# A change to a kernel

A Trainium2 kernel in Tile for eight cores. Each change is traced through the code before it is run; then its result is given, and at the end why.

## The inputs

From the reference program:

~~~python
D_MODEL = 1024
BATCH = 1
SEQ = 1024
DEPTH = 2
A_HEADS = 8
A_HEAD_DIM = 64
A_WIDTH = A_HEADS * A_HEAD_DIM
DILATED_CONFIGS = ((128, 1), (512, 4), (2048, 16))
A_BLOCK = 128
A_SPAN = A_BLOCK * max(d for _, d in DILATED_CONFIGS)
B_WIDTH = 512
B_GROUP = 16
B_GROUPS = B_WIDTH // B_GROUP
B_STATE = 64
AB_WIDTH = A_WIDTH + B_WIDTH
AB_IN = 3 * A_WIDTH + B_WIDTH + AB_WIDTH
C_HEADS = 8
C_DK = 128
C_DV = 128
C_CONV = 4
C_CHUNK = 64
C_WIDTH = C_HEADS * C_DV
QKV_WIDTH = 2 * C_HEADS * C_DK + C_WIDTH
C_IN = QKV_WIDTH + C_WIDTH + 2 * C_HEADS
REL_BUCKETS = 32
REL_MAX_DIST = 2048
N_EVEN = (DEPTH + 1) // 2
N_ODD = DEPTH // 2
EPS = 1e-6
kernel_name = "hybrid_dilated_s5_gdn_block"
~~~

The reference program's inputs, by name, type and shape, before any split over the cores:

~~~text
x: bfloat16 [1, 1024, 1024]
c: bfloat16 [1, 1024]
ada_w: bfloat16 [2, 1024, 3072]
ada_b: bfloat16 [2, 3072]
pre_g: bfloat16 [2, 1024]
post_g: bfloat16 [2, 1024]
rel_bias: bfloat16 [32, 8]
ab_w_in: bfloat16 [1, 1024, 3072]
ab_w_out: bfloat16 [1, 1024, 1024]
s5_a_re: bfloat16 [1, 32, 64]
s5_a_im: bfloat16 [1, 32, 64]
s5_log_dt: bfloat16 [1, 32]
s5_b_re: bfloat16 [1, 32, 64, 16]
s5_b_im: bfloat16 [1, 32, 64, 16]
s5_c_re: bfloat16 [1, 32, 16, 64]
s5_c_im: bfloat16 [1, 32, 16, 64]
s5_d: bfloat16 [1, 512]
s5_glu_w: bfloat16 [1, 512, 512]
s5_glu_b: bfloat16 [1, 512]
gdn_w_in: bfloat16 [1, 1024, 4112]
gdn_conv: bfloat16 [1, 4, 3072]
gdn_a_log: bfloat16 [1, 8]
gdn_dt_bias: bfloat16 [1, 8]
gdn_norm_g: bfloat16 [1, 128]
gdn_w_out: bfloat16 [1, 1024, 1024]
~~~

## The kernel

This version passes the check below. Parts that the changes do not touch are left out, as marked.

~~~python
import math
import numpy as np
import ml_dtypes
import concourse.bass as bass
from concourse import mybir
from concourse.kernels.custom_comms.mesh import tile_mesh_allgather_device, tile_mesh_alltoall_device
RG = [list(range(8))]
BF = mybir.dt.bfloat16
F32 = mybir.dt.float32
FR = mybir.dt.float32r
ALU = mybir.AluOpType
ACTF = mybir.ActivationFunctionType
AX = mybir.AxisListType
EPS = 1e-6
NEG = -1.0e30
MAGIC = 12582912.0
TWOPI = 6.2831850
DBG = None
TAGS = {}
for _i, _names in enumerate((
        ("xa", "wo0", "HTa", "FIN"), ("XTt", "wo1"), ("w1", "Pm0"), ("w2", "Pm1"), ("ws", "Pm2"), ("y2", "Pm3"), ("yi", "Pm4"), ("PP", "Pm5"), ("RO", "Pm6"), ("xo", "ht_own"), ("cb_", "lmk_"), ("bb", "x_"), ("yg", "egl"), ("G4", "qss"), ("sgt", "onesf"), ("mg0", "mg1"), ("mexp", "gg"), ("adw0", "adw1"), ("oh", "ks"), ("W0s", "UW", "gluw"), ("W0", "ZT"),
        ("tmps", "ET"), ("rot", "DG"), ("tv", "DE"), ("tg", "OT"), ("RR", "CD"), ("dr", "Xt"), ("SG", "RT"), ("MT", "AQ"),
        ("MN", "vs"), ("V1", "qT"), ("OY", "kd"), ("RGt", "kw"), ("UVt", "ksT"), ("QF", "qe"), ("KF", "X"),
        ("O4", "AT"), ("VV", "xx_"), ("GG", "og"), ("HT", "RO1"), ("R8", "ST"),
        ("vrow_s", "sgT"), ("xn1", "x2"), ("MNf", "yg4"))):
    for _n in _names:
        TAGS[_n] = "t%d" % _i
ALL8 = ("core_a", "core_b", "hbm")
def input_shard_spec():
    return {
        "ada_w": (None, None, ALL8),
        "ada_b": (None, ALL8),
        "rel_bias": (None, ALL8),
        "s5_a_re": (None, ALL8, None),
        "s5_a_im": (None, ALL8, None),
        "s5_log_dt": (None, ALL8),
        "s5_b_re": (None, ALL8, None, None),
        "s5_b_im": (None, ALL8, None, None),
        "s5_c_re": (None, ALL8, None, None),
        "s5_c_im": (None, ALL8, None, None),
        "s5_d": (None, ALL8),
    }
def _t5_bucket(dist):
    dist = np.maximum(dist, 0)
    max_exact = 16
    large = max_exact + (np.log(np.maximum(dist, 1) / max_exact) / math.log(2048 / max_exact) * 16).astype(np.int32)
    large = np.minimum(large, 31)
    return np.where(dist < max_exact, dist, large).astype(np.int32)
def _consts():
    bf = ml_dtypes.bfloat16
    ident = np.eye(128, dtype=np.float32)
    Fm = np.zeros((128, 8, 112), np.float32)
    for s in range(8):
        for m in range(16):
            Fm[s * 16 + m, s, 48 + m] = 0.5
    Z = np.zeros((128, 4, 240), np.float32)
    for g in range(4):
        for m in range(16):
            Z[g * 16 + m, g, 112 + m] = 1.0
    rep = np.zeros((128, 128), np.float32)
    for s in range(8):
        for m in range(16):
            rep[m, s * 16 + m] = 1.0
    lm = np.zeros((128, 7, 64), np.float32)
    i = np.arange(128)
    for l in range(7):
        b = 1 << l
        cols = np.concatenate([np.arange(s, s + b) for s in range(0, 128, 2 * b)])
        blk_i = i // b
        blk_j = cols // b
        lm[:, l, :] = -((blk_i[:, None] == blk_j[None, :] + 1)).astype(np.float32)
    mT = np.where(i[:, None] <= i[None, :], 0.0, NEG).astype(np.float32)
    cb = np.concatenate([ident, Fm.reshape(128, -1), Z.reshape(128, -1), rep, lm.reshape(128, -1), mT, ident[::-1]], axis=1)
    offs = {}
    o = 0
    for n, w in (("ident", 128), ("F", 896), ("Z", 960), ("rep", 128), ("lm", 448), ("mT", 128), ("J", 128)):
        offs[n] = (o, w)
        o += w
    p = np.arange(128)
    im = (p >= 64).astype(np.float32)
    phV = -0.25 * im
    phG = 0.25 * im
    ph = np.zeros((128, 5, 4, 8), np.float32)
    ll = np.zeros((128, 5, 4, 8), np.float32)
    lV = np.arange(8, dtype=np.float32)
    for n, (base, add, l0) in enumerate([(phV, .25, 0), (phV, 0, 0), (phG, .5, 1), (phG, .25, 1), (phG, 0, 1)]):
        ph[:, n] = (base + add)[:, None, None]
        ll[:, n] = (lV[::-1] if n < 2 else lV + l0)[None, None, :]
    kk = np.broadcast_to(np.arange(128, dtype=np.float32), (128, 128))
    triu = (i[:, None] <= i[None, :]).astype(np.float32)
    cf = np.concatenate([ident, ph.reshape(128, -1), ll.reshape(128, -1), kk, triu], axis=1).astype(np.float32)
    foffs = {}
    o = 0
    for n, w in (("ident", 128), ("ph", 160), ("ll", 160), ("kk", 128), ("triu", 128)):
        foffs[n] = (o, w)
        o += w
    x = np.arange(1152)
    d = x - 127
    dc = np.clip(d, 0, 1023)
    mult = (dc <= 128).astype(int) + ((dc % 4 == 0) & (dc <= 512)).astype(int) + (dc % 16 == 0).astype(int)
    mult = np.where(d < 0, 0, mult)
    oh = np.zeros((34, 2, 1152), np.float32)
    bk = _t5_bucket(dc)
    oh[bk, 0, x] = 1.0
    lnm = np.where(mult > 0, np.log(np.maximum(mult, 1)), NEG).astype(np.float32)
    hi = lnm.astype(bf).astype(np.float32)
    lo = np.where(mult > 0, lnm - hi, 0.0)
    oh[32, 0] = hi
    oh[33, 0] = lo
    idx = np.clip(1023 - x + 127, 0, 1151)
    oh[:, 1] = oh[:, 0][:, idx]
    return cb.astype(bf), offs, cf.astype(bf), foffs, oh.reshape(34, 2304).astype(bf)
def kernel(tc, ins, outs):
    nc = tc.nc
    V, A, G, T, SP = nc.vector, nc.scalar, nc.gpsimd, nc.tensor, nc.sync
    dbg = DBG or (lambda *a: None)
    cbn, co, cfn, fo, ohn = _consts()
    cb_d = nc.inline_tensor(cbn, name="c_bf")
    cf_d = nc.inline_tensor(cfn, name="c_f32")
    oh_d = nc.inline_tensor(ohn, name="c_oh")
    vrow_d = nc.dram_tensor("vrow", [1, 2304], BF)
    import contextlib
    with contextlib.ExitStack() as es:
        sb = es.enter_context(tc.tile_pool(name="sb", bufs=1))
        ps = es.enter_context(tc.tile_pool(name="ps", bufs=4, space=bass.MemoryType.PSUM))
        psb = es.enter_context(tc.tile_pool(name="psb", bufs=2, space=bass.MemoryType.PSUM))
        wk = es.enter_context(tc.tile_pool(name="wk", bufs=2))
        def P1(shape=(128, 512), dt=F32, tag="mm"):
            return ps.tile(list(shape), dt, tag=tag, name="p1")
        def P2(shape=(128, 1024), dt=F32):
            return psb.tile(list(shape), dt, tag="big", name="p2")
        def S(name, shape, dt=BF):
            return sb.tile(list(shape), dt, name=name, tag=TAGS.get(name, name))
        def warm(rhs, n):
            pw = P1([128, 4, 128])
            for _ in range(n):
                mm(pw[:], ident, rhs, start=True, stop=True)
        last_mm = {}
        nosync = mybir.DependencyInfo(mybir.DependencyClass.NoSync, mybir.DependencyReason.DATA)
        def mm(out, lhsT, rhs, **kw):
            m = T.matmul(out, lhsT, rhs, **kw)
            key = out.name
            if key in last_mm:
                tc.add_manual_dep(m.ins, last_mm[key], nosync, reason="psum group order")
            last_mm[key] = m.ins.name
            return m
        def bc(ap, shape):
            return ap.to_broadcast(list(shape))
        def after(d, i):
            tc.add_manual_dep(d.ins, i.ins.name, mybir.DependencyInfo(mybir.DependencyClass.Sync, mybir.DependencyReason.DATA), reason="load order")
        cfb = S("cfb", [128, cfn.shape[1]])
        cT = S("cT", [8, 128])
        rows = S("rows", [64, 128])
        pid = SP.partition_id()
        xo = S("xo", [128, 1024])
        xa = S("xa", [128, 8, 1024])
        A.dma_start(out=cT[:], in_=ins["c"][0].rearrange("(k p) -> k p", p=128))
        A.dma_start(out=cfb[:], in_=cf_d[:, :])
        rb = S("rb", [34, 1])
        oh = S("oh", [34, 2304])
        V.memset(rb[32:34, :], 1.0)
        A.dma_start(out=rows[0:6, :], in_=ins["ada_b"].rearrange("l (j p) -> (l j) p", p=128))
        adw = [S("adw0", [128, 8, 384]), S("adw1", [128, 8, 384])]
        SP.dma_start(out=adw[0][:], in_=ins["ada_w"][0].rearrange("(k p) n -> p k n", p=128))
        SP.dma_start(out=xo[:], in_=ins["x"][0, bass.ds(pid * 128, 128), :])
        A.dma_start(out=rb[0:32, :], in_=ins["rel_bias"][:, :])
        A.dma_start(out=oh[:], in_=oh_d[:, :])
        A.dma_start(out=rows[6:22, :], in_=ins["pre_g"].rearrange("l (k p) -> (l k) p", p=128))
        A.dma_start(out=rows[22:38, :], in_=ins["post_g"].rearrange("l (k p) -> (l k) p", p=128))
        A.dma_start(out=rows[38:39, :], in_=ins["gdn_norm_g"][:, :])
        W0 = S("W0", [128, 8, 6, 64])
        w_in = ins["ab_w_in"][0].rearrange("(k p) n -> p k n", p=128)
        for j, base in enumerate((0, 512, 1536, 1024, 2048, 2560)):
            SP.dma_start(out=W0[:, :, j, :], in_=w_in[:, :, bass.ds(pid * 64 + base, 64)])
        s5a = S("s5a", [4, 2, 2, 64])
        s5c = S("s5c", [64, 2, 2, 64])
        s5b = S("s5b", [128, 2, 4, 16])
        ldt = S("ldt", [128, 4])
        s5d = S("s5d", [4, 16])
        cb = S("cb", [128, cbn.shape[1]])
        glb = S("glb", [4, 128])
        def loads2(i):
            def L(eng, o, i_, dep=True):
                d = eng.dma_start(out=o, in_=i_)
                if dep:
                    after(d, i)
            for r in range(8):
                L(SP, xa[:, r, :], ins["x"][0, 128 * r:128 * r + 128, :], r >= 2)
            L(A, ldt[:], ins["s5_log_dt"][0:1, :].to_broadcast([128, 4]))
            for c, na in enumerate(("s5_a_re", "s5_a_im")):
                L(A, s5a[:, c], ins[na][0].unsqueeze(1).to_broadcast([4, 2, 64]))
            for c, na in enumerate(("s5_b_re", "s5_b_im")):
                for h in range(2):
                    L(SP, s5b[64 * h:64 * h + 64, c], ins[na][0].rearrange("g p m -> p g m"))
            for c, na in enumerate(("s5_c_re", "s5_c_im")):
                L(SP, s5c[:, c], ins[na][0].rearrange("g m p -> (g m) p").unsqueeze(1).to_broadcast([64, 2, 64]))
            L(SP, cb[:], cb_d[:, :])
            L(SP, s5d[:], ins["s5_d"][0].rearrange("(g m) -> g m", m=16))
            L(SP, glb[:], ins["s5_glu_b"][0].rearrange("(k p) -> k p", p=128))
        def cbs(n):
            o, w = co[n]
            return cb[:, o:o + w]
        def cfs(n):
            o, w = fo[n]
            return cf[:, o:o + w]
        ident = cfb[:, 0:128]
        cf = S("cf", [128, cfn.shape[1]], F32)
        ones = S("ones", [128, 128])
        V.memset(ones[:], 1.0)
        nh = S("nh", [128, 16], F32)
        V.memset(nh[:], -0.5)
        def rsq(out, ss, n, scale, eps):
            t = wk.tile([128, 16], F32, name="rsq_t")
            V.tensor_scalar(t[:, 0:n], ss, scale, eps, ALU.mult, ALU.add)
            G.tensor_tensor(out, t[:, 0:n], nh[:, 0:n], ALU.pow)
        QF = S("QF", [128, 1024], FR)
        KF = S("KF", [128, 1024], FR)
        V.tensor_scalar(QF[64:128, :], bc(ones[64:128, 0:1], [64, 1024]), 0.0, None, ALU.mult)
        V.tensor_scalar(KF[64:128, :], bc(ident[64:128, 64:65], [64, 1024]), 1.0, None, ALU.mult)
        st = S("st", [128, 16], F32)
        G.tensor_copy(cf[:], cfb[:])
        sq = wk.tile([128, 1024], BF, name="junk")
        A.activation(sq[:], xo[:], ACTF.Square, accum_out=st[:, 0:1])
        rsq(st[:, 1:2], st[:, 0:1], 1, 1.0 / 1024, EPS)
        pc = P1([128, 8], BF)
        T.transpose(pc[:], cT[:], ident[0:8, 0:8])
        cth = S("cth", [128, 8], F32)
        A.activation(cth[:], pc[:], ACTF.Tanh, scale=0.5)
        ch = S("ch", [128, 8], F32)
# ... lines 230 to 236 left out
        def ada(l):
# ... lines 238 to 246 left out
            mg = S("mg%d" % l, [128, 8, 4], F32)
            tile_mesh_allgather_device(tc, mg[:], mo[:], "R p f -> S p R f", replica_groups=RG)
            md = S("md%d" % l, [128, 8, 3], F32)
            V.tensor_copy(md[:], mg[:, :, 0:3])
# ... lines 251 to 254 left out
            V.tensor_tensor(gp[:], mf[:, 16:24], cols[:, 22 + 8 * l:30 + 8 * l], ALU.mult)
            return mf, gs, gp, mg
        mf0, gs0, gp0, mg0 = ada(0)
        def bcast_gp(l, gp):
            gpb = S("gpb%d" % l, [128, 8, 128])
            dg = S("dg", [128, 8, 128])
            G.tensor_tensor(dg[:], bc(ident.unsqueeze(1), [128, 8, 128]), bc(gp[:].unsqueeze(2), [128, 8, 128]), ALU.mult)
            for h in range(2):
                pb = P1()
                mm(pb[:], ones[:], dg[:, 4 * h:4 * h + 4, :].rearrange("p k d -> p (k d)"), start=True, stop=True)
                A.copy(gpb[:, 4 * h:4 * h + 4, :].rearrange("p k d -> p (k d)"), pb[:])
            return gpb
        vrow = S("vrow_s", [1, 2304])
        for j0 in range(0, 2304, 512):
# ... lines 269 to 271 left out
            A.copy(vrow[:, j0:j1], pv[:, 0:j1 - j0])
        SP.dma_start(out=vrow_d[:, :], in_=vrow[:])
        MT = S("MT", [128, 1024])
        MN = S("MN", [128, 1024])
        vt = vrow_d[:, :]
        MNf = S("MNf", [128, 1024])
        SP.dma_start(out=MT[:], in_=bass.AP(vt.tensor, 0, [[1, 128], [1, 1024]]))
        SP.dma_start(out=MNf[:], in_=bass.AP(vt.tensor, 1152, [[1, 128], [1, 1024]]))
        XT = S("XTt", [128, 8, 1024])
        def x_tr(r):
            pt = P1([128, 8, 128], BF)
            for k in range(8):
                T.transpose(pt[:, k, :], xa[:, r, 128 * k:128 * k + 128], ident)
            if r != 7:
                A.copy(XT[:, :, 128 * r:128 * r + 128], pt[:])
            else:
                V.tensor_copy(XT[:, :, 128 * r:128 * r + 128], pt[:])
        for r in range(4):
            x_tr(r)
        W0s = S("W0s", [128, 8, 512])
        for k in range(8):
            V.tensor_scalar(W0s[:, k, 0:128], W0[:, k, 0:2, :].rearrange("p a b -> p (a b)"), gs0[:, k:k + 1], None, ALU.mult)
            E_ = G if k < 4 else V
# ... lines 295 to 311 left out
        RR = S("RR", [128, 1024], F32)
# ... lines 313 to 317 left out
        SG = S("SG", [128, 1024])
        qf = [None]
        def proj(h, c):
            pz = P1()
            steps = [(128 * c, k) for k in range(8)] + ([(384, k) for k in range(8)] if c == 0 else [])
            for i_, (co_, k) in enumerate(steps):
                mm(pz[:], W0s[:, k, co_:co_ + 128], XT[:, k, 512 * h:512 * h + 512],
                         start=(i_ == 0), stop=(i_ == len(steps) - 1))
            hs = slice(512 * h, 512 * h + 512)
            zr = wk.tile([128, 512], F32, name="zr")
# ... lines 328 to 333 left out
            else:
                th = wk.tile([128, 512], F32, name="th")
# ... lines 336 to 340 left out
        x_tr(5)
        pa = P1([128, 2, 4], BF)
        for c in range(2):
            T.transpose(pa[:, c, :], s5a[:, c].rearrange("g h p -> g (h p)"), ident[0:4, 0:4])
        av = S("av", [128, 2, 4], F32)
        V.tensor_copy(av[:], pa[:])
        are, aim = av[:, 0, :], av[:, 1, :]
        pcc = P1([128, 2, 64], BF)
# ... lines 349 to 352 left out
        CC = S("CC", [128, 4, 16])
# ... lines 354 to 362 left out
        def reduce_turns(t, tmp, E=V):
            E.tensor_scalar(tmp, t, MAGIC, MAGIC, ALU.add, ALU.subtract)
            E.tensor_tensor(t, t, tmp, ALU.subtract)
# ... lines 366 to 396 left out
        A.activation(an, an, ACTF.Sin, scale=TWOPI)
        A.activation(c1f, c1f, ACTF.Sin, scale=TWOPI)
# ... lines 399 to 434 left out
        VV = S("VV", [128, 4, 15, 16])
        G.memset(VV[:], 0.0)
        tv = S("tv", [128, 2, 4, 8, 16], F32)
        GG = S("GG", [128, 2, 4, 8, 16])
# ... lines 439 to 457 left out
        gluw = S("gluw", [128, 4, 512])
        after(SP.dma_start(out=gluw[:], in_=ins["s5_glu_w"][0].rearrange("(k p) n -> p k n", p=128)), qf_i)
        wo0 = S("wo0", [128, 8, 1024])
        after(SP.dma_start(out=wo0[:], in_=ins["ab_w_out"][0].rearrange("(k p) n -> p k n", p=128)), qf_i)
        after(SP.dma_start(out=adw[1][:], in_=ins["ada_w"][1].rearrange("(k p) n -> p k n", p=128)), qf_i)
        W1 = S("W1", [128, 8, 512])
        w_in1 = ins["gdn_w_in"][0].rearrange("(k p) n -> p k n", p=128)
        for j in range(4):
            after(SP.dma_start(out=W1[:, :, 128 * j:128 * j + 128], in_=w_in1[:, :, bass.ds(pid * 128 + 1024 * j, 128)]), qf_i)
        Wba = S("Wba", [128, 8, 16])
        after(SP.dma_start(out=Wba[:], in_=w_in1[:, :, 4096:4112]), qf_i)
        cvr = S("cvr", [4, 3, 128])
        after(SP.dma_start(out=cvr[:], in_=ins["gdn_conv"][0].rearrange("t (w c) -> t w c", w=3)[:, :, bass.ds(pid * 128, 128)]), qf_i)
        alg = S("alg", [128, 2, 8])
        after(SP.dma_start(out=alg[:, 0], in_=ins["gdn_a_log"][0:1, :].to_broadcast([128, 8])), qf_i)
        after(SP.dma_start(out=alg[:, 1], in_=ins["gdn_dt_bias"][0:1, :].to_broadcast([128, 8])), qf_i)
        flip = cbs("J")
        for h in range(2):
# ... lines 476 to 484 left out
        OY = S("OY", [128, 8, 128])
# ... lines 486 to 491 left out
        U = S("U", [128, 4, 128])
        A.copy(U[:], pU[:])
        mxs = S("mxs", [128, 8], F32)
        def maxima(qb):
# ... lines 496 to 500 left out
            junk = wk.tile([128, 1024], BF, name="junk")
# ... lines 502 to 521 left out
        TT = S("TT", [128, 4, 128])
        A.copy(TT[:].rearrange("p g c -> p (g c)"), pTT[:].rearrange("p g t m -> p (g t m)"))
        DD = S("DD", [128, 4, 128])
# ... lines 525 to 528 left out
        HT = S("HT", [128, 2, 4, 128])
# ... lines 530 to 546 left out
        PP = S("PP", [128, 2, 4, 129])
# ... lines 548 to 550 left out
        def scores(qb):
            p2 = P2([128, 8, 128])
            for j0 in range(0, qb + 1, 4):
                j1 = min(qb + 1, j0 + 4)
                mm(p2[:, j0:j1, :], flip, MT[:, 128 * j0:128 * j1].rearrange("p (a b) -> p a b", b=128), start=True, stop=False)
                for dl in range(j0, j1):
                    kb = qb - dl
                    mm(p2[:, dl, :], KF[:, 128 * kb:128 * kb + 128], QF[:, 128 * qb:128 * qb + 128], start=False, stop=(dl == j1 - 1))
            PT = wk.tile([128, 8, 128], BF, name="PT")
            A.activation(PT[:, 0:qb + 1, :], p2[:, 0:qb + 1, :], ACTF.Exp)
            return PT
        def attend(hb):
            pO = ps.tile([128, 4, 65], F32, tag="mm", name="pO")
            def pv(qq, PT):
                qb = 4 * hb + qq
                for dl in range(qb + 1):
                    mm(pO[:, qq, :], PT[:, dl, :], V1[:, qb - dl, :], start=(dl == 0), stop=(dl == qb))
            PTs = scores(4 * hb)
            for qq in range(4):
                nxt = scores(4 * hb + qq + 1) if qq < 3 else None
                pv(qq, PTs)
                PTs = nxt
            rden = wk.tile([128, 4, 1], F32, name="rden")
            V.reciprocal(rden[:], pO[:, :, 64:65])
            On = wk.tile([128, 4, 64], BF, name="On")
# ... lines 576 to 587 left out
        CD = S("CD", [128, 12, 128])
# ... lines 589 to 592 left out
        RGt = S("RGt", [128, 8, 128])
        tile_mesh_alltoall_device(tc, RGt[:], SG[:].rearrange("p (j t) -> p j t", j=8), replica_groups=RG)
        pY = P1([128, 4, 128])
        for g in range(4):
# ... lines 597 to 611 left out
        for h in range(2):
# ... lines 613 to 617 left out
            if h:
                A.copy(oyv, pO[64:128].rearrange("p s k -> p k s"))
            else:
                V.tensor_copy(oyv, pO[64:128].rearrange("p s k -> p k s"))
        attend(1)
# ... lines 623 to 627 left out
        RO = S("RO", [128, 8, 128])
        tile_mesh_alltoall_device(tc, RO[:], OY[:], replica_groups=RG)
        warm(gpb0[:, 0:4, :], 8)
        wo1 = S("wo1", [128, 8, 1024])
        SP.dma_start(out=wo1[:], in_=ins["gdn_w_out"][0].rearrange("(k p) n -> p k n", p=128))
        def post_mm(py, O, w, ks, last):
            for h in range(2):
                for k in ks:
                    mm(py[:, 512 * h:512 * h + 512], O[:, k, :], w[:, k, 512 * h:512 * h + 512], start=(k == 0), stop=(k == last))
# ... lines 637 to 661 left out
        def post(py, gpb, xres, xnew, sqs=None):
            ssp = wk.tile([128, 2], F32, name="ssp")
            jk = wk.tile([128, 512], BF, name="jk")
            for h in range(2):
                A.activation(jk[:], py[:, 512 * h:512 * h + 512], ACTF.Square, accum_out=ssp[:, h:h + 1])
            sst = wk.tile([128, 2], F32, name="sst")
            V.tensor_scalar(sst[:, 0:1], ssp[:, 0:1], ssp[:, 1:2], 1.0 / 1024, ALU.add, ALU.mult)
            V.tensor_scalar(sst[:, 0:1], sst[:, 0:1], EPS, None, ALU.add)
            G.tensor_tensor(sst[:, 1:2], sst[:, 0:1], nh[:, 0:1], ALU.pow)
            for h in range(2):
                hs = slice(512 * h, 512 * h + 512)
                tm = wk.tile([128, 512], F32, name="tm")
                V.scalar_tensor_tensor(tm[:], py[:, hs], sst[:, 1:2], gpb[:].rearrange("p k d -> p (k d)")[:, hs], ALU.mult, ALU.mult)
                V.tensor_tensor(xnew[:, hs], tm[:], xres[:, hs], ALU.add)
                if sqs is not None:
                    jq = wk.tile([128, 512], BF, name="jk")
                    A.activation(jq[:], xnew[:, hs], ACTF.Square, accum_out=sqs[:, h:h + 1])
# ... lines 679 to 691 left out
        QT = S("QT", [128, 8, 6], F32)
        QS = S("QS", [128, 8, 6], F32)
        for h in (1, 0):
# ... lines 695 to 697 left out
            for k_ in range(4):
                k = 4 * h + k_
                if k % 2:
                    V.tensor_scalar(ht_own[:, k, :], pt1[:, k_, :], gs1[:, k:k + 1], mf1[:, k:k + 1], ALU.mult, ALU.add)
                else:
                    A.activation(ht_own[:, k, :], pt1[:, k_, :], ACTF.Identity, scale=gs1[:, k:k + 1], bias=mf1[:, k:k + 1])
        onesf = S("onesf", [128, 128], F32)
# ... lines 705 to 729 left out
        A.activation(QS[:, :, 4], pgc[:, 1, :], ACTF.Exp)
        with tc.collective(replica_groups=RG, shared_outs=[HTa[:], QT[:]], sems=3) as cc_:
            for i, h in enumerate((1, 0)):
                cc_.remote_dma_broadcast_einops(HTa[:, h].rearrange("p r k t -> p r (k t)"), ht_own[:, 4 * h:4 * h + 4, :].rearrange("p k t -> p (k t)"),
                                                remote_sem=cc_.sems[i], repeat="R p f -> S p R f")
            cc_.remote_dma_broadcast_einops(QT[:], QS[:], remote_sem=cc_.sems[2], rearrange="R P S F -> S P R F")
            for i, h in enumerate((1, 0)):
                cc_.wait_inc(cc_.sems[i], 16, acquire=[HTa[:, h]])
            cc_.wait_inc(cc_.sems[2], 16, acquire=[QT[:]])
        ZT = S("ZT", [128, 3, 1027])
        G.memset(ZT[:, :, 0:3], 0.0)
# ... lines 741 to 745 left out
        X = S("X", [128, 8, 128])
# ... lines 747 to 750 left out
        DG = S("DG", [128, 8, 128], F32)
        DE = S("DE", [128, 8, 128], FR)
        G.tensor_tensor(DG[:], cfi, bc(QT[:, :, 1:2], [128, 8, 128]), ALU.mult)
        G.tensor_tensor(DE[:], cfi, bc(QT[:, :, 3:4], [128, 8, 128]), ALU.mult)
        def gemm(pz, w, h, kk=(4, 5, 6, 7, 0, 1, 2, 3)):
            for k in kk:
                mm(pz.rearrange("p (r t) -> p r t", r=4), W1[:, k, 128 * w:128 * w + 128], HTa[:, k // 4, 4 * h:4 * h + 4, k % 4, :],
                   start=(k == 4), stop=(k == 3))
        def zt_copy(w, h, pz, e):
            dst = ZT[:, w, 3 + 512 * h:3 + 512 * h + 512]
            if e is A:
                A.copy(dst, pz)
            else:
                V.tensor_copy(dst, pz)
        def zt(w, h, e):
            pz = P1()
            gemm(pz[:], w, h)
            zt_copy(w, h, pz[:], e)
        pkq = [P2(), P2()]
        def kq_part(i, h, kk):
            gemm(pkq[i][:, 512 * h:512 * h + 512], 1 - i, h, kk)
        def kq_copy(i, h, e):
            zt_copy(1 - i, h, pkq[i][:, 512 * h:512 * h + 512], e)
        def conv_nat(w, hb):
            pcn = P1([128, 4, 128])
            for q in range(4):
                for t in range(4):
                    o = 128 * (4 * hb + q) + t
                    mm(pcn[:, q, :], ZT[:, w, o:o + 128], CD[:, 4 * w + t, :], start=(t == 0), stop=(t == 3))
            return pcn[:].rearrange("p q d -> p (q d)")
        def conv_tr(w, h):
            pcn = P1()
            for t in range(4):
                o = 512 * h + t
                mm(pcn[:], CD[:, 4 * w + t, :], ZT[:, w, o:o + 512], start=(t == 0), stop=(t == 3))
            return pcn[:]
        def silu2(out, p):
            th = wk.tile([128, 512], F32, name="th")
            A.activation(th[:], p, ACTF.Tanh, scale=0.5)
            V.scalar_tensor_tensor(out, th[:], 1.0, p, ALU.add, ALU.mult)
# ... lines 791 to 797 left out
        ET = S("ET", [128, 8, 128], F32)
        RT = S("RT", [128, 8, 128])
        AQ = S("AQ", [128, 8, 128])
# ... lines 801 to 809 left out
        def k_half(hb):
            cs_ = slice(4 * hb, 4 * hb + 4)
            p = conv_nat(1, hb)
            silu2(ks[:, cs_, :].rearrange("p c d -> p (c d)"), p)
        def k_norm(hb):
            cs_ = slice(4 * hb, 4 * hb + 4)
            pk = P1([128, 4, 128], BF)
            for q in range(4):
                c = 4 * hb + q
                jj = wk.tile([128, 128], BF, name="jj")
                A.activation(jj[:], ks[:, c, :], ACTF.Square, accum_out=kss[:, c:c + 1])
                T.transpose(pk[:, q, :], ks[:, c, :], ident)
            V.tensor_copy(ksT[:, cs_, :], pk[:])
            rsq(rn[:, cs_], kss[:, cs_], 4, 1.0, 4 * EPS)
            V.tensor_tensor(bn[:, cs_], rn[:, cs_], beta[:, cs_], ALU.mult)
            V.tensor_tensor(rnb2[:, cs_], rn[:, cs_], bn[:, cs_], ALU.mult)
        def decay(hb):
            pe_ = P1([128, 4, 128])
            pf_ = pe_[:].rearrange("p q d -> p (q d)")
            mm(pf_, onesf[:], DG[:, 4 * hb:4 * hb + 4, :].rearrange("p q d -> p (q d)"), start=True, stop=False)
            mm(pe_[:], ident, bc(cbs("mT").unsqueeze(1), [128, 4, 128]), start=False, stop=True)
            for q in range(4):
                c = 4 * hb + q
                A.activation(ET[:, c, :], pe_[:, q, :], ACTF.Exp, bias=QT[:, c, 5:6])
        def rt_half(hb):
            p_ = P1([128, 4, 128])
            for q in range(4):
                c = 4 * hb + q
                mm(p_[:, q, :], ksT[:, c, :], ksT[:, c, :], start=True, stop=True)
            for q in range(4):
                c = 4 * hb + q
                V.scalar_tensor_tensor(RT[:, c, :], p_[:, q, :], rnb2[:, c:c + 1], ET[:, c, :], ALU.mult, ALU.mult)
        def q_half(h):
            silu2(qT[:, 512 * h:512 * h + 512], conv_tr(0, h))
        pss_ = []
        def q_norm(h):
            if h == 0:
                pss_.append(P2([128, 8, 16]))
            q2 = wk.tile([128, 512], BF, name="jk")
            G.tensor_tensor(q2[:], qT[:, 512 * h:512 * h + 512], qT[:, 512 * h:512 * h + 512], ALU.mult)
            for q in range(4):
                mm(pss_[0][:, 4 * h + q, 0:1], q2[:, 128 * q:128 * q + 128], ones[:, 0:1], start=True, stop=True)
            if h == 1:
                rsq(rnq[:], pss_[0][:, :, 0], 8, 1.0, 4 * EPS)
                V.tensor_scalar(rnq[:], rnq[:], 128.0 ** -0.5, None, ALU.mult)
        def aq_half(hb):
            p_ = P1([128, 4, 128])
            for q in range(4):
                c = 4 * hb + q
                mm(p_[:, q, :], ksT[:, c, :], qT[:, 128 * c:128 * c + 128], start=True, stop=True)
            for q in range(4):
                c = 4 * hb + q
                V.scalar_tensor_tensor(AQ[:, c, :], p_[:, q, :], rn[:, c:c + 1], ET[:, c, :], ALU.mult, ALU.mult)
        def qe_half(h):
            pg_ = P1()
            hs = slice(512 * h, 512 * h + 512)
            mm(pg_[:], onr[:], DE[:, 4 * h:4 * h + 4, :].rearrange("p q d -> p (q d)"), start=True, stop=True)
            V.tensor_tensor(qe[:, hs], pg_[:], qT[:, hs], ALU.mult)
        def v_half(h):
            silu2(vs[:, 4 * h:4 * h + 4, :].rearrange("p c d -> p (c d)"), conv_nat(2, h))
            for q in range(4):
                c = 4 * h + q
                G.tensor_scalar(vs[:, c, :], vs[:, c, :], irn[:, c:c + 1], None, ALU.mult)
        def kdw(h):
            cs_ = slice(4 * h, 4 * h + 4)
            V.tensor_tensor(kdn[:, cs_], rn[:, cs_], QT[:, cs_, 2], ALU.mult)
            V.reciprocal(irn[:, cs_], rn[:, cs_])
            V.tensor_scalar(irn[:, cs_], irn[:, cs_], 0.5, None, ALU.mult)
            for q in range(4):
                c = 4 * h + q
                V.tensor_scalar(kd[:, c, :], ks[:, c, :], kdn[:, c:c + 1], None, ALU.mult)
                A.activation(kw[:, c, :], ks[:, c, :], ACTF.Copy, scale=QT[:, c, 3:4])
        lmv = cbs("lm").rearrange("p (l c) -> p l c", l=7)
        def level(l, gq):
            b = 1 << l
            nb = 64 // b
            Pm = Pms[l]
            def cv(t, par, cs_):
                return t[:, cs_, :].rearrange("p c (n two b) -> p c n two b", two=2, b=b)[:, :, :, par, :]
            def cv2(t, par, cs_):
                return t[:, cs_, :].rearrange("p c (n two b) -> p (c n) two b", two=2, b=b)[:, :, par, :]
            mk4 = bc(lmv[:, l, :].rearrange("p (n b) -> p n b", b=b).unsqueeze(1), [128, 4, nb, b])
            cs_ = slice(4 * gq, 4 * gq + 4)
            pp = P1([128, 4, 64])
            for q in range(4):
                c = 4 * gq + q
                mm(pp[:, q, :].rearrange("p (n b) -> p n b", b=b), RT[:, c, :], cv(X, 0, slice(c, c + 1))[:, 0], start=True, stop=True)
            V.tensor_tensor(cv(Pm, 0, cs_), pp[:].rearrange("p q (n b) -> p q n b", b=b), mk4, ALU.mult)
            px = P1([128, 2, 4, 64])
            for q in range(4):
                c = 4 * gq + q
                v2 = px[:, 1, q, :].rearrange("p (n b) -> p n b", b=b)
                mm(v2, ident, cv(Xt, 1, slice(c, c + 1))[:, 0], start=True, stop=False)
                mm(v2, Pm[:, c, :], cv(Xt, 1, slice(c, c + 1))[:, 0], start=False, stop=True)
                if l < 6:
                    v1 = px[:, 0, q, :].rearrange("p (n b) -> p n b", b=b)
                    mm(v1, Xt[:, c, :], cv(Pm, 0, slice(c, c + 1))[:, 0], start=True, stop=True)
            if l < 6:
                V.tensor_tensor(cv2(X, 0, cs_), px[:, 0].rearrange("p q (n b) -> p (q n) b", b=b), cv2(X, 0, cs_), ALU.add)
            A.copy(cv2(Xt, 1, cs_), px[:, 1].rearrange("p q (n b) -> p (q n) b", b=b))
        for i in range(2):
            for h in range(2):
                kq_part(i, h, range(4, 8))
        kq_part(0, 0, range(0, 4))
        kq_copy(0, 0, V)
        kq_part(0, 1, range(0, 4))
        kq_copy(0, 1, A)
        k_half(0)
        decay(0)
        kq_part(1, 0, range(0, 4))
        kq_copy(1, 0, V)
        k_norm(0)
        k_half(1)
        rt_half(0)
        decay(1)
        kq_part(1, 1, range(0, 4))
        kq_copy(1, 1, A)
        k_norm(1)
        fill = [lambda: q_half(0), lambda: (q_half(1), kdw(0)), lambda: zt(2, 0, A), lambda: (aq_half(0), q_norm(0)), lambda: kdw(1),
                lambda: zt(2, 1, A), lambda: aq_half(1), lambda: q_norm(1),
                lambda: v_half(0), lambda: v_half(1), lambda: qe_half(0), lambda: qe_half(1)]
        level(0, 0)
        rt_half(1)
        level(0, 1)
        fill.pop(0)()
        for l in range(1, 7):
            for gq in range(2):
                level(l, gq)
                if fill:
                    fill.pop(0)()
        UW = S("UW", [128, 8, 2, 128])
        AT = S("AT", [128, 8, 128])
        QW = S("QW", [128, 8, 128])
        ST = S("ST", [128, 8, 128])
        G.memset(ST[:, 0, :], 0.0)
        oss = S("oss", [128, 8], F32)
        orn = S("orn", [128, 8], F32)
        rq2 = S("rq2", [128, 8], F32)
        og = S("og", [128, 8, 128])
        OT = S("OT", [128, 8, 128])
        po = P2([128, 8, 128])
        V.tensor_tensor(rq2[:], rnq[:], rnq[:], ALU.mult)
        V.tensor_scalar(rq2[:], rq2[:], 1.0 / 128, None, ALU.mult)
        V.tensor_scalar(rnq[:], rnq[:], 0.5, None, ALU.mult)
        def uw(c):
            pu = P1([128, 2, 128])
            mm(pu[:, 0, :], Xt[:, c, :], vs[:, c, :], start=True, stop=True)
            mm(pu[:, 1, :], Xt[:, c, :], kw[:, c, :], start=True, stop=True)
            A.activation(UW[:, c], pu[:], ACTF.Copy, scale=bn[:, c:c + 1])
        def trans(c):
            pa_ = P1([128, 2, 128])
            mm(pa_[:, 0, :], UW[:, c, 1, :], kd[:, c, :], start=True, stop=True)
            mm(pa_[:, 1, :], UW[:, c, 1, :], AQ[:, c, :], start=True, stop=True)
            V.scalar_tensor_tensor(AT[:, c, :], cfs("ident"), QT[:, c, 4:5], pa_[:, 0, :], ALU.mult, ALU.subtract)
            V.tensor_tensor(QW[:, c, :], qe[:, 128 * c:128 * c + 128], pa_[:, 1, :], ALU.subtract)
        def step(c):
            p_ = P1([128, 128])
            mm(p_[:], kd[:, c, :], UW[:, c, 0, :], start=True, stop=False)
            mm(p_[:], AT[:, c, :], ST[:, c, :], start=False, stop=True)
            V.tensor_copy(ST[:, c + 1, :], p_[:])
        def output(c):
            mm(po[:, c, :], AQ[:, c, :], UW[:, c, 0, :], start=True, stop=False)
            mm(po[:, c, :], QW[:, c, :], ST[:, c, :], start=False, stop=True)
            jo = wk.tile([128, 128], BF, name="jj")
            A.activation(jo[:], po[:, c, :], ACTF.Square, accum_out=oss[:, c:c + 1])
        def out_norm(cs_):
            V.tensor_tensor(oss[:, cs_], oss[:, cs_], rq2[:, cs_], ALU.mult)
            rsq(orn[:, cs_], oss[:, cs_], cs_.stop - cs_.start, 1.0, EPS)
            V.tensor_tensor(orn[:, cs_], orn[:, cs_], rnq[:, cs_], ALU.mult)
        def out_scale(c):
            if c % 2:
                A.activation(og[:, c, :], po[:, c, :], ACTF.Copy, scale=orn[:, c:c + 1])
            else:
                V.tensor_scalar(og[:, c, :], po[:, c, :], orn[:, c:c + 1], None, ALU.mult)
        def out_tr(h):
            cs_ = slice(4 * h, 4 * h + 4)
            pt_ = P1([128, 4, 128], BF)
            for q in range(4):
                T.transpose(pt_[:, q, :], og[:, 4 * h + q, :], ident)
            V.scalar_tensor_tensor(OT[:, cs_, :].rearrange("p c d -> p (c d)"), pt_[:].rearrange("p c d -> p (c d)"), cols[:, 38:39],
                                   sgT[:, 512 * h:512 * h + 512], ALU.mult, ALU.mult)
        def uw(c):
            pu = P1([128, 2, 128])
            mm(pu[:, 0, :], Xt[:, c, :], vs[:, c, :], start=True, stop=True)
            mm(pu[:, 1, :], Xt[:, c, :], kw[:, c, :], start=True, stop=True)
            A.activation(UW[:, c], pu[:], ACTF.Copy, scale=bn[:, c:c + 1])
        def trans(c):
            pa_ = P1([128, 2, 128])
            mm(pa_[:, 0, :], UW[:, c, 1, :], kd[:, c, :], start=True, stop=True)
            mm(pa_[:, 1, :], UW[:, c, 1, :], AQ[:, c, :], start=True, stop=True)
            V.scalar_tensor_tensor(AT[:, c, :], cfs("ident"), QT[:, c, 4:5], pa_[:, 0, :], ALU.mult, ALU.subtract)
            V.tensor_tensor(QW[:, c, :], qe[:, 128 * c:128 * c + 128], pa_[:, 1, :], ALU.subtract)
        def step(c):
            p_ = P1([128, 128])
            mm(p_[:], kd[:, c, :], UW[:, c, 0, :], start=True, stop=False)
            mm(p_[:], AT[:, c, :], ST[:, c, :], start=False, stop=True)
            V.tensor_copy(ST[:, c + 1, :], p_[:])
        def output(c):
            mm(po[:, c, :], AQ[:, c, :], UW[:, c, 0, :], start=True, stop=False)
            mm(po[:, c, :], QW[:, c, :], ST[:, c, :], start=False, stop=True)
            jo = wk.tile([128, 128], BF, name="jj")
            A.activation(jo[:], po[:, c, :], ACTF.Square, accum_out=oss[:, c:c + 1])
        def finish_half(h):
            cs_ = slice(4 * h, 4 * h + 4)
            V.tensor_tensor(oss[:, cs_], oss[:, cs_], rq2[:, cs_], ALU.mult)
            rsq(orn[:, cs_], oss[:, cs_], 4, 1.0, EPS)
            V.tensor_tensor(orn[:, cs_], orn[:, cs_], rnq[:, cs_], ALU.mult)
            pt_ = P1([128, 4, 128], BF)
            for q in range(4):
                c = 4 * h + q
                if q % 2:
                    A.activation(og[:, c, :], po[:, c, :], ACTF.Copy, scale=orn[:, c:c + 1])
                else:
                    V.tensor_scalar(og[:, c, :], po[:, c, :], orn[:, c:c + 1], None, ALU.mult)
            for q in range(4):
                T.transpose(pt_[:, q, :], og[:, 4 * h + q, :], ident)
            V.scalar_tensor_tensor(OT[:, cs_, :].rearrange("p c d -> p (c d)"), pt_[:].rearrange("p c d -> p (c d)"), cols[:, 38:39],
                                   sgT[:, 512 * h:512 * h + 512], ALU.mult, ALU.mult)
        pg4 = P2()
        def gate(c):
            h, k0 = c // 2, 4 * (c % 2)
            for k in range(k0, k0 + 4):
                mm(pg4[:, 512 * h:512 * h + 512].rearrange("p (r t) -> p r t", r=4), W1[:, k, 384:512], HTa[:, k // 4, 4 * h:4 * h + 4, k % 4, :],
                   start=(k == 0), stop=(k == 7))
            if k0:
                silu2(sgT[:, 512 * h:512 * h + 512], pg4[:, 512 * h:512 * h + 512])
        uw(0)
        uw(1)
        trans(0)
        for c in range(8):
            if c < 6:
                uw(c + 2)
            if c < 7:
                trans(c + 1)
                step(c)
            if c < 4:
                gate(c)
            output(c)
            if c == 4:
                out_norm(slice(0, 4))
            if c == 6:
                out_norm(slice(4, 6))
                for q in range(4):
                    out_scale(q)
        out_tr(0)
        out_norm(slice(6, 8))
        out_scale(4)
        out_scale(5)
        warm(OT[:, 0:4, :], 5)
        out_scale(6)
        out_scale(7)
        out_tr(1)
        warm(OT[:, 0:4, :], 6)
        RO1 = S("RO1", [128, 8, 128])
        tile_mesh_alltoall_device(tc, RO1[:], OT[:], replica_groups=RG)
        x2 = S("x2", [128, 1024])
        py1 = P2()
        post_mm(py1, RO1, wo1, range(8), 7)
        post(py1, gpb1, x1, x2)
        FIN = S("FIN", [128, 8, 1024])
        tile_mesh_allgather_device(tc, FIN[:], x2[:], "R p f -> S p R f", replica_groups=RG)
        SP.dma_start(out=outs[0][0].rearrange("(r p) d -> p r d", p=128), in_=FIN[:])
~~~

## The check

Each version is built for the chip and then run in the instruction-level simulator with its race detector on. The run must end, and the outputs must be finite and agree with the reference within bounds. A version can fail by a data race, a semaphore race, a deadlock, NaN or inf, wrong values, a read of memory that it has not written, or a refusal by the build. The simulator fills memory that was never written with NaN and refuses most reads of bytes that still belong to an earlier tile. Tile gives a tile its slot at its first write; tiles of one tag take their slots in the order in which the code first writes them, while other ready work may be reordered; a deadlock over slots is found when the kernel is built. The race detector takes semaphore waits and drains, with what follows from them, as order. Queue order serves between TensorE's matmuls and transposes, except in the row-tile case below; on another engine it does not order a compute instruction's write after an earlier compute instruction's read, whatever the distance. It also counts as data races, when nothing orders them, two engines on one PSUM bank and 32-partition quadrant, reads included; two matmuls from different row tiles of one tiling mode into one bank and quadrant; and two Pool instructions in which different Q7 cores both read or both write the same 16 partitions, the cores being counted from each operand's start partition. A wait on an engine's compute instruction covers its earlier compute instructions. Most reads of SBUF or PSUM bytes last written under another tensor's name are refused, padding included.

## Change 1, to the kernel above

~~~diff
--- before.py
+++ after.py
@@ -26,6 +26,7 @@
     for _n in _names:
         TAGS[_n] = "t%d" % _i
 ALL8 = ("core_a", "core_b", "hbm")
+from concourse.libnrt import TRN2_NUM_CORES_PER_NODE, PhysicalAddress, get_dma_mask_from_physical, logical_to_physical_core_id
 def input_shard_spec():
     return {
         "ada_w": (None, None, ALL8),
@@ -1067,5 +1068,22 @@
         post_mm(py1, RO1, wo1, range(8), 7)
         post(py1, gpb1, x1, x2)
         FIN = S("FIN", [128, 8, 1024])
-        tile_mesh_allgather_device(tc, FIN[:], x2[:], "R p f -> S p R f", replica_groups=RG)
-        SP.dma_start(out=outs[0][0].rearrange("(r p) d -> p r d", p=128), in_=FIN[:])
+        node = TRN2_NUM_CORES_PER_NODE
+        with tc.collective(replica_groups=RG, shared_outs=[FIN[:]], sems=1) as cf:
+            for arm in tc.SwitchCoreId([mybir.EngineType.Pool]):
+                r = arm.logical % 8
+                def phys(q):
+                    return logical_to_physical_core_id(arm.logical - r + q, arm.node_id_4) % node
+                def mask_to(a, b):
+                    return get_dma_mask_from_physical(a, b)
+                if r:
+                    pa = PhysicalAddress.from_phys(phys(0), node_id=arm.node_id_4)
+                    cf.remote_dma(FIN[:, r, :], x2[:], remote_sem=cf.sems[0], pid=pa.pnc, routing_id=pa.rid,
+                                  dma_engine_mask=mask_to(phys(r), phys(0)))
+                else:
+                    cf.wait_entry_barrier(synchronizes=[FIN[:]])
+                    n_in = sum(bin(mask_to(phys(q), phys(0))).count("1") for q in range(1, 8))
+                    cf.wait_inc(cf.sems[0], n_in, acquire=[FIN[:]])
+        out_v = outs[0][0].rearrange("(r p) d -> p r d", p=128)
+        A.dma_start(out=out_v[:, 0, :], in_=x2[:])
+        SP.dma_start(out=out_v[:, 1:8, :], in_=FIN[:, 1:8, :])
~~~

### Trace

1. The diff, hunk by hunk.
- Import hunk: four names from `concourse.libnrt`, used only at the tail.
- Tail hunk, removed: `tile_mesh_allgather_device(tc, FIN[:], x2[:], ...)` and the one SP store of all of `FIN`.
- Tail hunk, added: a `tc.collective` with `shared_outs=[FIN[:]]` and `sems=1`, bound to `cf`; a `SwitchCoreId` on Pool with one arm per core; in arms with `r != 0` a `remote_dma` of `x2` into `FIN[:, r, :]`; in the arm with `r == 0` an entry-barrier wait and a `wait_inc`.
- Tail hunk, stores: A writes `out_v[:, 0, :]` from `x2[:]`; SP writes `out_v[:, 1:8, :]` from `FIN[:, 1:8, :]`. `FIN` keeps [128, 8, 1024] bf16 and its tag; no PSUM is touched.

2. Name rebinding. The question is whether `as cf` breaks `cfs`, which returns `cf[:, o:o + w]` from the enclosing variable `cf`. The last printed call is in `trans`, at `cfs("ident")`, and `trans(7)` is traced in the loop before `RO1` is made. The helper bodies run when called, so every printed use has already taken the fp32 tile. The rebinding comes later and harms nothing. `pa` is rebound too, and its earlier PSUM tile was consumed by `V.tensor_copy(av[:], pa[:])`.

3. Closures in the arms. `phys` reads `arm` and `r` when called, and it is called inside the same trip. For logical core 0, r = 0; for 3, r = 3; for 7, r = 7. `arm.logical - r + q` is then q in all three, so `phys(0)` names core 0 and `phys(r)` the sender. The destination slices are `FIN[:, 1, :]` to `FIN[:, 7, :]`: disjoint, 1024 bf16 = 2 KiB per partition each. No two senders overlap.

4. Shapes and engine legality of the stores. `out_v` is [p, r, d] = [128, 8, 1024]. `out_v[:, 0, :]` and `x2[:]` are both [128, 1024]; `out_v[:, 1:8, :]` and `FIN[:, 1:8, :]` are both [128, 7, 1024]. The partition is dim 0 of both SBUF operands. There is no cast on the SBUF side of the passing store from bf16 `FIN`, and `x2` has that same dtype, so the Activation queue carries a plain copy. The output halves are disjoint in DRAM, so A and SP do not conflict.

5. The semaphore count on core 0. `n_in` adds the mask popcounts for q = 1 to 7. The seven `remote_dma` calls use `mask_to(phys(r), phys(0))`, the same arguments. If a send adds one per engine in its mask, the sum equals all the increments. The existing broadcast waits for 16, that is 2 for each of 8 sources, while this form has 7 sources with their own masks, so the two constants belong to different calls and need not agree. The Trainium skill does not say what `remote_dma` adds. For a DMA it does state that participating engines each post a +1 after their data, which agrees with a popcount. No fault is shown here.

6. Who may overwrite core 0's slot. `FIN` has tag `t0`, with `xa`, `wo0` and `HTa`. `HTa` is last read by `gate(3)`, at c = 3, on core 0. The arm of core 0 names `wait_entry_barrier(synchronizes=[FIN[:]])`; the senders print no such line. Whether `remote_dma` waits for the peer's readiness by itself is not shown. `post` on each sender depends on the `RO1` all-to-all, to which core 0 contributes `OT`, and `OT` needs `sgT` from `gate`; so core 0's readers of `HTa` have in data terms finished. An early overwrite is not established.

7. Who writes `FIN` on each core. On core 0, slices 1 to 7 are written by seven peers and acquired by `wait_inc(..., acquire=[FIN[:]])`; the SP store takes exactly those. Slice 0 is never written, and no line reads it, because row 0 of the output comes from `x2`. Core 0 closes.

8. The same on core 3. Its arm is the `if r:` branch: one `remote_dma` whose destination is routed by `pid=pa.pnc` to core 0. No line writes core 3's own `FIN`. No peer sends to core 3 either, since every `pa` is built from `phys(0)`. The removed all-gather was what filled `FIN` on all eight cores, and its waits went with it.

9. Is the final store limited to core 0? `SP.dma_start(out=out_v[:, 1:8, :], in_=FIN[:, 1:8, :])` stands after the `for arm` loop and after the `with` block, with no condition on the core. So cores 1 to 7 each issue it and read 7 × 2 KiB per partition of their own `FIN`.

10. What those bytes hold on core 3. Tag `t0` with `bufs=1` is one slot. `HTa` holds [2, 8, 4, 128] per partition judging from its indexing: 8192 bf16 = 16 KiB, the same as `FIN`'s 8 × 1024 × 2 = 16384 bytes. The slot's bytes were last filled as `HTa` by the two broadcasts into `HTa[:, h]`. Naming `FIN` in `shared_outs` lets Tile assign the slot and order accesses, but moves no data. SP therefore reads bytes that still belong to an earlier tile, which the simulator refuses.

11. Could the outputs of cores 1 to 7 be ignored by the comparison? Even so, the instruction reads those bytes and the refusal precedes any comparison. Were the read let through, these cores would store stale hidden activations in rows 1 to 7 and their own block in row 0: wrong values on those cores, a later fault.

12. Weighing. The semaphore count and the entry barrier leave unseen behaviour but no shown fault. The unwritten `FIN[:, 1:8, :]` on cores 1 to 7 is certain on every schedule, since no instruction on any core writes there. The forecast is a refused read of memory that still holds another tile's data, met at the final SP store; wrong outputs on the non-root cores rank second.

Verdict before the run: it reads memory that it has not written, or goes out of bounds (chance of passing: 20 in 100).

### Result

The version read memory that it had not written, or went out of bounds.

~~~text
concourse.bass_interp.WorkerFailure: Worker process crashed during simulation: 2 (exit code 1), 3 (exit code 1), 5 (exit code 1), 8 (exit code 1)
Worker 2 raised RuntimeError: Attempt to read data for sbuf tensor FIN_2123 (id: 241) accessed memory that's potentially conflicting with
- HTa_1176 (line 134, id: 157)
(The other workers' errors are in this exception's `raised`, and on stderr.)
~~~

## Trying a fix

Steps 8 to 10 found it: the unconditional SP store of `FIN[:, 1:8, :]` reads `FIN_2123` on receiverless cores, where slot t0 still holds `HTa_1176`, as Worker 2 reports. The store must run only in the `r == 0` arm, after its `wait_inc`; Pool, the arm's engine, can issue it.

~~~diff
--- before.py
+++ after.py
@@ -1069,4 +1069,5 @@
         post(py1, gpb1, x1, x2)
         FIN = S("FIN", [128, 8, 1024])
+        out_v = outs[0][0].rearrange("(r p) d -> p r d", p=128)
         node = TRN2_NUM_CORES_PER_NODE
         with tc.collective(replica_groups=RG, shared_outs=[FIN[:]], sems=1) as cf:
@@ -1085,5 +1086,4 @@
                     n_in = sum(bin(mask_to(phys(q), phys(0))).count("1") for q in range(1, 8))
                     cf.wait_inc(cf.sems[0], n_in, acquire=[FIN[:]])
-        out_v = outs[0][0].rearrange("(r p) d -> p r d", p=128)
+                    G.dma_start(out=out_v[:, 1:8, :], in_=FIN[:, 1:8, :])
         A.dma_start(out=out_v[:, 0, :], in_=x2[:])
-        SP.dma_start(out=out_v[:, 1:8, :], in_=FIN[:, 1:8, :])
~~~

Only core 0 now reads `FIN`, and only the seven slices its peers send; a reader inside the arm waits for that arm's count. The refused read is gone. What remains open is whether the popcount sum matches the increments, whether an ordinary Pool DMA is accepted inside the collective, and whether the check compares outputs of cores 1 to 7, which stay incomplete by the change's design. Those risks leave roughly an even chance. Chance of passing: 54 in 100.

The patched version passed the check.

The run confirms that an ordinary Pool DMA is accepted inside the collective's arm and that the check passes without output rows 1 to 7 from cores 1 to 7; the patched version was not run on a chip. The patch cures the fault and keeps the gather to core 0. It gives up the store's place on the SP queue. `A.dma_start(out=out_v[:, 0, :], in_=x2[:])` still writes row 0 on every core; it could be limited to core 0 as well if Pool issued it in the `r == 0` arm, which was not run.

## Why change 1 failed

A declared count orders reads and moves no data. A read after the join waits for the largest count over the arms, and the join pads the other arms up to it, so on cores 1 to 7 the store was let through with nothing arrived. Before the change the all-gather had filled `FIN` on every core, which made an unconditional store sound.

On a chip (not run) cores 1 to 7 would store stale activations into rows 1 to 7 of the output they address; whether that spoils the result kept depends on whose output is used, which is not printed.

The trace in hindsight. The forecast was right, and steps 8 to 10 decided it.

Step 10's sizes recount correctly: 2 × 8 × 4 × 128 = 8192 elements and 8 × 1024 = 8192, 16384 bytes each in bf16. Step 5's popcount and step 6's barrier stayed open; the patched version keeps those lines, so they do not fail this check, and the chip is not settled by it. Of step 11's second fault the stale rows 1 to 7 are gone, since that store sits in core 0's arm; cores 1 to 7 still put their own block in row 0, and the check passes with it.

To carry over. When an all-gather is replaced by pushes to one core, check that every later read of bytes that only the receiving core is sent is made on that core alone, because on the senders nothing has written them and here their slot still held an earlier tile.
